# A change to a kernel

A Trainium2 kernel in Tile for eight cores. Each change is traced through the code before it is run; then its result is given, and at the end why.

## The inputs

From the reference program:

~~~python
D_MODEL = 1024
BATCH = 1
SEQ = 2048
DEPTH = 2
HEAD_DIM = 64
ATTN_W = D_MODEL // 2
N_Q_HEADS = ATTN_W // HEAD_DIM
N_KV_HEADS = N_Q_HEADS // 4
GQA_GROUP = N_Q_HEADS // N_KV_HEADS
KV_W = N_KV_HEADS * HEAD_DIM
CONV_W = D_MODEL // 4
CONV_HEADS = CONV_W // HEAD_DIM
CONV_K = 3
FFT_W = D_MODEL // 4
FFT_GROUP_DIM = 64
FFT_GROUPS = FFT_W // FFT_GROUP_DIM
MIX_W = ATTN_W + CONV_W + FFT_W
IN_SIZES = (ATTN_W, KV_W, KV_W, ATTN_W, CONV_W, CONV_W, CONV_W, CONV_W, FFT_W, FFT_W)
IN_W = sum(IN_SIZES)
GRID_W = 64
ROPE_THETA = 10000.0
ROPE_HALF = HEAD_DIM // 2
Q_BLOCK = 128
RMS_EPS = 1e-6
LN_EPS = 1e-5
DEEPNORM_ALPHA = (2 * DEPTH) ** 0.25
DEEPNORM_BETA = (8 * DEPTH) ** -0.25
ADA_SCALE = 0.1
kernel_name = "hybrid_parallel_heads_deepnorm_encoder"
_drawn_inputs = setup_float32
def setup_float32(seed: int = 0) -> dict:
    key = jax.random.key(0)
    ks = jax.random.split(key, 12)
    f32 = jnp.float32
    x = jax.random.normal(ks[0], (BATCH, SEQ, D_MODEL), f32)
    c = jax.random.normal(ks[1], (BATCH, D_MODEL), f32)
    w_ada = jax.random.normal(ks[2], (DEPTH, D_MODEL, 3 * D_MODEL), f32) * (D_MODEL ** -0.5) * ADA_SCALE
    b_ada = jax.random.normal(ks[3], (DEPTH, 3 * D_MODEL), f32) * 0.01
    w_in = jax.random.normal(ks[4], (DEPTH, D_MODEL, IN_W), f32) * (D_MODEL ** -0.5)
    q_gain = 1.0 + 0.05 * jax.random.normal(ks[5], (DEPTH, HEAD_DIM), f32)
    k_gain = 1.0 + 0.05 * jax.random.normal(ks[6], (DEPTH, HEAD_DIM), f32)
    conv_w = jax.random.normal(ks[7], (DEPTH, CONV_K, CONV_W), f32) * (CONV_K ** -0.5)
    f_mix = jax.random.normal(ks[8], (DEPTH, FFT_GROUPS, FFT_GROUP_DIM, FFT_GROUP_DIM), f32) * (FFT_GROUP_DIM ** -0.5)
    w_out = jax.random.normal(ks[9], (DEPTH, MIX_W, D_MODEL), f32) * (MIX_W ** -0.5) * DEEPNORM_BETA
    ln_g = 1.0 + 0.05 * jax.random.normal(ks[10], (DEPTH, D_MODEL), f32)
    ln_b = 0.01 * jax.random.normal(ks[11], (DEPTH, D_MODEL), f32)
    return {"x": x, "c": c, "w_ada": w_ada, "b_ada": b_ada, "w_in": w_in,
            "q_gain": q_gain, "k_gain": k_gain, "conv_w": conv_w, "f_mix": f_mix,
            "w_out": w_out, "ln_g": ln_g, "ln_b": ln_b}
def setup_float32(seed=0):
    import zlib
    import numpy as np
    out = dict(_drawn_inputs(seed))
    spreads = {}
    factors = {'b_ada': 8.0, 'q_gain': 8.0, 'k_gain': 8.0, 'ln_b': 3.952}
    for name, (base, spread) in spreads.items():
        noise = np.random.default_rng([zlib.crc32(name.encode()), seed]).standard_normal(out[name].shape)
        drawn = base * np.exp(spread * noise) if base else spread * noise
        out[name] = __import__('jax').numpy.asarray(drawn.astype(out[name].dtype))
    for name, factor in factors.items():
        out[name] = (out[name] * factor).astype(out[name].dtype)
    return out
def setup_inputs():
    return {k: jnp.asarray(v).astype(jnp.bfloat16) for k, v in setup_float32(0).items()}
~~~

## The kernel

This version passes the check below.

~~~python
import numpy as np
import ml_dtypes
import concourse.bass as bass
from concourse import mybir
BF = mybir.dt.bfloat16
F16 = mybir.dt.float16
F32 = mybir.dt.float32
ALU = mybir.AluOpType
ACTF = mybir.ActivationFunctionType
AX = mybir.AxisListType
G8 = [list(range(8))]
SEQ, D = 2048, 1024
ALPHA = float(4 ** 0.25)
def input_shard_spec():
    eight = ("core_a", "core_b", "hbm")
    return {"x": (None, eight, None), "w_ada": (None, None, eight)}
def _tables():
    inv = 1.0 / (10000.0 ** (np.arange(0, 32, 2, dtype=np.float64) / 32))
    s = np.arange(SEQ)
    ra = (s // 64)[:, None] * inv
    ca = (s % 64)[:, None] * inv
    cos = np.concatenate([np.cos(ra), np.cos(ra), np.cos(ca), np.cos(ca)], 1)
    sin = np.concatenate([-np.sin(ra), np.sin(ra), -np.sin(ca), np.sin(ca)], 1)
    rope = np.stack([cos, sin], 1).reshape(8, 2, 128, 2, 64).transpose(0, 2, 1, 3, 4)
    rope = np.ascontiguousarray(rope.reshape(8, 128, 256)).astype(np.float32)
    n = np.arange(SEQ)
    dft = np.empty((8, 128, 16, 512), np.float32)
    for r in range(8):
        k = np.arange(256) + 256 * r
        ang = 2 * np.pi * ((n[:, None] * k[None, :]) % SEQ) / SEQ
        m = np.concatenate([np.cos(ang), np.sin(ang)], 1) / np.sqrt(SEQ)
        dft[r] = m.reshape(8, 2, 128, 512).transpose(2, 1, 0, 3).reshape(128, 16, 512)
    dft = dft.reshape(8, 128, 16 * 512).astype(ml_dtypes.bfloat16)
    c = np.arange(64)
    ang = 2 * np.pi * ((c[:, None] * c[None, :]) % 64) / 64
    chan = np.zeros((2, 128, 128), np.float32)
    for i in range(2):
        sl = slice(64 * i, 64 * i + 64)
        chan[0, sl, sl] = np.cos(ang) / 8 * 0.5
        chan[1, sl, sl] = -np.sin(ang) / 8 * 0.5
    chan = np.ascontiguousarray(chan.transpose(1, 0, 2)).reshape(128, 256).astype(ml_dtypes.bfloat16)
    mask = np.zeros((8, 128, 2, 8), np.float32)
    for r in range(8):
        if r > 0:
            mask[r, :, 0, r - 1] = 1
        if r < 7:
            mask[r, :, 1, r + 1] = 1
    mask = mask.reshape(8, 128, 16)
    ident = np.eye(128, dtype=np.float32)
    return rope, dft, chan, mask, ident
def kernel(tc, ins, outs):
    nc = tc.nc
    out = outs[0]
    rope_np, dft_np, chan_np, mask_np, ident_np = _tables()
    rope_d = nc.inline_tensor(rope_np, name="c_rope")
    dft_d = nc.inline_tensor(dft_np, name="c_dft")
    chan_d = nc.inline_tensor(chan_np, name="c_chan")
    mask_d = nc.inline_tensor(mask_np, name="c_mask")
    idb_d = nc.inline_tensor(ident_np.astype(ml_dtypes.bfloat16), name="c_idb")
    idh_d = nc.inline_tensor(ident_np.astype(np.float16), name="c_idh")
    pid = nc.sync.partition_id()
    with (
        tc.sbuf_pool(name="cst", bufs=1) as cst,
        tc.sbuf_pool(name="wk", bufs=2) as wk,
        tc.psum_pool(name="pm", bufs=2) as pm_,
        tc.psum_pool(name="ps", bufs=2) as ps_,
        tc.psum_pool(name="po", bufs=1) as po_,
        tc.psum_pool(name="pb", bufs=1) as pb_,
    ):
        def mm(dtype=F32, shape=(128, 2, 512)):
            return pm_.tile(list(shape), dtype, tag="mm", name="mm")
        def sm(dtype=F32, shape=(128, 512)):
            return ps_.tile(list(shape), dtype, tag="s2", name="sm")
        def pb(dtype=F32, shape=(128, 512)):
            return pb_.tile(list(shape), dtype, tag="pb", name="pb")
        def one(big, dtype=F32, shape=(128, 512)):
            return mm(dtype, shape) if big else pb(dtype, shape)
        xs = [cst.tile([128, D], BF, name=f"x0_{rt}") for rt in range(2)]
        cT = cst.tile([128, 8], BF, name="cT")
        wada = [cst.tile([128, 8, 384], BF, name=f"wada{l}", tag="wada") for l in range(2)]
        idb = cst.tile([128, 128], BF, name="idb")
        idh = cst.tile([128, 128], F16, name="idh")
        bc = cst.tile([60, 128], BF, name="bc")
        rope = cst.tile([128, 2, 2, 64], F32, name="rope")
        mask = cst.tile([128, 2, 8], F32, name="mask")
        gains = cst.tile([128, 2, 2, 64], BF, name="gains")
        COLS = [(512, 768), (2304, 2560), (1280, 1536), (1792, 2048), (0, 512), (768, 1280), (2048, 2304), (2560, 2816), (1536, 1792)]
        win = [[cst.tile([128, 8, b - a], BF, name=f"win{l}_{i}", tag=f"win{i}") for i, (a, b) in enumerate(COLS)] for l in range(2)]
        wout = [cst.tile([128, 8, D], BF, name=f"wout{l}", tag="wout") for l in range(2)]
        dft = cst.tile([128, 16, 512], BF, name="dft")
        chan = cst.tile([128, 2, 128], BF, name="chan")
        fm = cst.tile([128, 2, 2, 128], BF, name="fm")
        lng = [cst.tile([128, D], BF, name=f"lng{l}", tag="lng") for l in range(2)]
        lnb = [cst.tile([128, D], BF, name=f"lnb{l}", tag="lnb") for l in range(2)]
        lds, gates_ld = [], []
        SYNC = mybir.DependencyInfo(mybir.DependencyClass.Sync, mybir.DependencyReason.DATA)
        def ld(out, in_, **kw):
            d = nc.sync.dma_start(out=out, in_=in_, **kw)
            if gates_ld:
                tc.add_manual_dep(d.ins, gates_ld[0].ins.name, SYNC, reason="the modulation exchange goes first")
            if len(lds) >= 3:
                tc.add_manual_dep(d.ins, lds[-3].ins.name, SYNC, reason="keep the DMA queues short")
            lds.append(d)
            return d
        lda = nc.scalar.dma_start
        lda(out=cT[:], in_=ins["c"].rearrange("o (j p) -> p (o j)", p=128), allow_slow_non_contiguous=True)
        lda(out=idb[:], in_=idb_d[:, :])
        lda(out=bc[0:48, :], in_=ins["b_ada"].rearrange("l (t p) -> (l t) p", p=128))
        lda(out=bc[48:60, :], in_=ins["conv_w"].rearrange("l j (t p) -> (l j t) p", p=128))
        lda(out=idh[:], in_=idh_d[:, :])
        ld(out=wada[0][:], in_=ins["w_ada"][0].rearrange("(j p) n -> p j n", p=128))
        for rt in range(2):
            ld(out=xs[rt][:], in_=ins["x"][0, rt * 128:(rt + 1) * 128, :])
        wv = [ins["w_in"][l].rearrange("(j p) n -> p j n", p=128) for l in range(2)]
        def load_w(l, idx):
            for i in idx:
                a, b = COLS[i]
                ld(out=win[l][i][:], in_=wv[l][:, :, a:b])
        ld(out=rope[:].rearrange("p a b c -> p (a b c)"), in_=rope_d[bass.ds(pid, 1), :, :].rearrange("o p f -> p (o f)"))
        load_w(0, [0, 1])
        for l in range(2):
            for i, nm in enumerate(("q_gain", "k_gain")):
                lda(out=gains[:, l, i, :], in_=ins[nm][l:l + 1, :].partition_broadcast(128).rearrange("p o f -> p (o f)"))
        warm = cst.tile([128, 1], F32, name="warm")
        nc.vector.memset(warm[:], 0.0)
        nc.scalar.activation(warm[:], warm[:], ACTF.Exp)
        mhalf = cst.tile([128, 16], F32, name="mhalf")
        nc.vector.memset(mhalf[:], -0.5)
        ones = cst.tile([128, 128], BF, name="ones")
        nc.vector.memset(ones[:], 1.0)
        def load_out(l):
            for i in range(2):
                ld(out=wout[l][:, 4 * i:4 * i + 4, :], in_=ins["w_out"][l, 512 * i:512 * i + 512, :].rearrange("(j p) n -> p j n", p=128))
            ld(out=lng[l][:], in_=ins["ln_g"][l:l + 1, :].partition_broadcast(128).rearrange("p o f -> p (o f)"))
            ld(out=lnb[l][:], in_=ins["ln_b"][l:l + 1, :].partition_broadcast(128).rearrange("p o f -> p (o f)"))
        def load_rest():
            load_w(0, [2, 3, 4])
            ld(out=mask[:].rearrange("p a b -> p (a b)"), in_=mask_d[bass.ds(pid, 1), :, :].rearrange("o p f -> p (o f)"))
            load_w(0, [5, 6, 7, 8])
            ld(out=chan[:].rearrange("p a b -> p (a b)"), in_=chan_d[:, :])
            nc.gpsimd.memset(fm[:], 0.0)
            for l in range(2):
                for g in range(4):
                    po = 64 * (g % 2)
                    ld(out=fm[po:po + 64, l, g // 2, po:po + 64], in_=ins["f_mix"][l, g])
            dftv = dft_d[bass.ds(pid, 1), :, :].rearrange("o p f -> p (o f)").rearrange("p (a b) -> p a b", b=512)
            for i in range(4):
                ld(out=dft[:, 4 * i:4 * i + 4, :], in_=dftv[:, 4 * i:4 * i + 4, :])
            ld(out=wada[1][:], in_=ins["w_ada"][1].rearrange("(j p) n -> p j n", p=128))
            load_out(0)
        modm = cst.tile([128, 2, 3], F32, name="modm")
        moda = [cst.tile([128, 8, 3], F32, name=f"moda{l}") for l in range(2)]
        mod = [cst.tile([128, 24], F32, name=f"mod{l}") for l in range(2)]
        bct = cst.tile([128, 60], F32, name="bct")
        def modulation(l):
            pmod = sm(F32, (128, 3))
            for t in range(3):
                for j in range(8):
                    nc.tensor.matmul(pmod[:, t:t + 1], wada[l][:, j, t * 128:(t + 1) * 128], cT[:, j:j + 1],
                                     start=(j == 0), stop=(j == 7))
            gates_ld.append(nc.vector.tensor_copy(modm[:, l, :], pmod[:]))
            if l == 0:
                pbt = pb(BF, (128, 60))
                nc.tensor.transpose(pbt[:, :], bc[:, :], idb[0:60, 0:60])
                nc.vector.tensor_copy(bct[:], pbt[:])
            with tc.collective(replica_groups=G8, shared_outs=[moda[l][:]], sems=1) as cc:
                i1 = cc.remote_dma_broadcast_einops(moda[l][:], modm[:, l, :], remote_sem=cc.sems[0], repeat="R p f -> S p R f")
                cc.wait_inc(cc.sems[0], i1, acquire=[moda[l][:]])
        def modulation_use(l):
            nc.vector.tensor_tensor(out=mod[l][:].rearrange("p (r t) -> p r t", t=3), in0=moda[l][:],
                                    in1=bct[:, l * 24:(l + 1) * 24].rearrange("p (r t) -> p r t", t=3), op=ALU.add)
            nc.vector.tensor_scalar(out=mod[l][:, 8:16], in0=mod[l][:, 8:16], scalar1=1.0, scalar2=None, op0=ALU.add)
        def rstd_of(dst, src, scale, eps, n):
            v = wk.tile([128, 16], F32, tag="ve", name="ve", bufs=4)
            nc.vector.tensor_scalar(out=v[:, 0:n], in0=src, scalar1=scale, scalar2=eps, op0=ALU.mult, op1=ALU.add)
            nc.gpsimd.tensor_tensor(out=dst, in0=v[:, 0:n], in1=mhalf[:, 0:n], op=ALU.pow)
        def ln_stats(src):
            st = wk.tile([128, 2, 6], F32, tag="st", name="st", bufs=4)
            mv = wk.tile([128, 2], F32, tag="mv", name="mv", bufs=4)
            rs = wk.tile([128, 1], F32, tag="rs", name="rs", bufs=4)
            for i in range(2):
                nc.vector.bn_stats(out=st[:, i, :], in_=src[:, i * 512:(i + 1) * 512])
            nc.vector.bn_aggr(out=mv[:], in_=st[:])
            rstd_of(rs[:], mv[:, 1:2], 1.0, 1e-5, 1)
            return mv, rs
        def ln_apply(dst, src, st):
            nc.vector.tensor_scalar(out=dst, in0=src, scalar1=st[0][:, 0:1], scalar2=st[1][:, 0:1], op0=ALU.subtract, op1=ALU.mult)
        def merge(*streams):
            todo = []
            for start, period, thunks in streams:
                todo += [(start + i * period, len(todo) + i, f) for i, f in enumerate(thunks)]
            for _, _, f in sorted(todo, key=lambda e: e[:2]):
                f()
        tabs = [cst.tile([128, 2, 2, 2, 64], F16, name=f"tab{l}") for l in range(2)]
        def rope_tables(l):
            tab = tabs[l]
            for rt in range(2):
                for i in range(2):
                    sc = 0.125 if i == 0 else 1.0
                    nc.vector.scalar_tensor_tensor(out=tab[:, rt, i, 0, :], in0=rope[:, rt, 0, :], scalar=sc, in1=gains[:, l, i, :],
                                                   op0=ALU.mult, op1=ALU.mult)
                    gsw = gains[:, l, i, :].rearrange("p (h s f) -> p h s f", h=2, s=2)[:, :, ::-1, :]
                    tv = tab[:, rt, i, 1, :].rearrange("p (h s f) -> p h s f", h=2, s=2)
                    rv = rope[:, rt, 1, :].rearrange("p (h s f) -> p h s f", h=2, s=2)
                    for h in range(2):
                        nc.vector.scalar_tensor_tensor(out=tv[:, h], in0=rv[:, h], scalar=sc, in1=gsw[:, h], op0=ALU.mult, op1=ALU.mult)
        hT = cst.tile([128, 8, 256], F16, name="hT")
        km = [cst.tile([128, 128], F16, name=f"km{rt}") for rt in range(2)]
        vu = [cst.tile([128, 388], BF, name=f"vu{rt}") for rt in range(2)]
        em = cst.tile([128, 2, 2], BF, name="em")
        vm = [vu[rt][:, 0:132].rearrange("p (g f) -> p g f", g=2) for rt in range(2)]
        um = [vu[rt][:, 132:388] for rt in range(2)]
        KX = [cst.tile([128, 2048], F16, name=f"KX{g}") for g in range(2)]
        QX = [cst.tile([128, 2, 256], F16, name=f"QX{i}") for i in range(2)]
        for rt in range(2):
            nc.gpsimd.memset(vm[rt][:, :, 64:66], 2.0)
        for g in range(2):
            nc.gpsimd.memset(KX[g][64:128, :], 0.0)
            nc.gpsimd.memset(KX[g][64:65, :], 1.0)
            nc.gpsimd.memset(QX[g][64:128], 0.0)
        kraw = cst.tile([128, 2, 2, 64], F32, name="kraw")
        kss = cst.tile([128, 2, 2], F32, name="kss")
        krs = cst.tile([128, 2, 2], F32, name="krs")
        text = cst.tile([128, 2, 258], F32, name="text")
        yT = cst.tile([128, 8, 256], BF, name="yT")
        gf = cst.tile([128, 2, 256], BF, name="gf")
        cbg = cst.tile([128, 2, 256], F32, name="cbg")
        cs = cst.tile([128, 2, 2, 128], BF, name="cs")
        g1 = cst.tile([128, D], BF, name="g1")
        qr = [cst.tile([128, 8, 66], F16, name=f"qr{rt}") for rt in range(2)]
        QA = [cst.tile([128, 4, 128], F16, name=f"QA{rt}") for rt in range(2)]
        ga = [cst.tile([128, 512], BF, name=f"ga{rt}") for rt in range(2)]
        ya = [cst.tile([128, 8, 64], BF, name=f"ya{rt}") for rt in range(2)]
        KAs = [[cst.tile([128, 8, 128], F16, name=f"KA{l}{rt}") for rt in range(2)] for l in range(2)]
        VUs = [[cst.tile([128, 8, 388], BF, name=f"VU{l}{rt}", tag=f"VU{l}0" if rt == 0 else "VUx1") for rt in range(2)] for l in range(2)]
        POB = po_.tile([128, 2, 2, 65], F32, tag="po", name="POB")
        EAs = [cst.tile([128, 8, 2, 2], BF, name=f"EA{l}") for l in range(2)]
        def gate(dst, ps, n):
            th = wk.tile([128, 512], BF, tag="th", name="th")[:, 0:n]
            nc.scalar.activation(th, ps, ACTF.Tanh, scale=0.5)
            nc.vector.scalar_tensor_tensor(out=dst, in0=th, scalar=1.0, in1=ps, op0=ALU.add, op1=ALU.mult)
        def wcols(l, j, a, b):
            for i, (c, d) in enumerate(COLS):
                if c <= a and b <= d:
                    return win[l][i][:, j, a - c:b - c]
        def proj_rows(l, ps, rt, a, b):
            for j in range(8):
                nc.tensor.matmul(ps, hT[:, j, rt * 128:(rt + 1) * 128], wcols(l, j, a, b), start=(j == 0), stop=(j == 7))
        def rows(rt):
            return slice(0, 256) if rt is None else slice(rt * 128, rt * 128 + 128)
        def proj_cols(l, ps, a, rt):
            for j in range(8):
                nc.tensor.matmul(ps, wcols(l, j, a, a + 128), hT[:, j, rows(rt)], start=(j == 0), stop=(j == 7))
        def sumsq(dst, src, nh):
            for h in range(nh):
                jk = wk.tile([128, 64], F32, tag="jk", name="jk")
                nc.scalar.activation(jk[:], src[:, h, :], ACTF.Square, accum_out=dst[:, h:h + 1])
        def rope_apply(dst, xn_, cosv, sinv, pre):
            n = int(np.prod(pre))
            t1 = wk.tile([128, 8, 64], F16, tag="t1", name="t1")[:, 0:n, :]
            t2 = wk.tile([128, 8, 64], F16, tag="t2", name="t2")[:, 0:n, :]
            for a in range(pre[0]) if len(pre) == 2 else [None]:
                m = pre[-1]
                o = 0 if a is None else a * m
                sl = slice(o, o + m)
                ct, sv = cosv(a), sinv(a)
                nc.vector.tensor_tensor(out=t1[:, sl], in0=xn_[:, sl], in1=ct.unsqueeze(1).to_broadcast([128, m, 64]), op=ALU.mult)
                xv = xn_[:, sl].rearrange("p n (h s f) -> p n h s f", h=2, s=2)
                t2v = t2[:, sl].rearrange("p n (h s f) -> p n h s f", h=2, s=2)
                svv = sv.rearrange("p (h s f) -> p h s f", h=2, s=2)
                for h in range(2):
                    nc.vector.tensor_tensor(out=t2v[:, :, h], in0=xv[:, :, h, ::-1, :],
                                            in1=svv[:, h].unsqueeze(1).to_broadcast([128, m, 2, 16]), op=ALU.mult)
            nc.vector.tensor_tensor(out=dst, in0=t1, in1=t2, op=ALU.add)
        def ln_rows(src):
            xn = wk.tile([128, D], F16, tag="xn", name="xn")
            ln_apply(xn[:], src[:], ln_stats(src))
            return xn
        def to_hT(l, rt, xn):
            pt = mm(F16, (128, 2, 1024))
            for j in range(8):
                nc.tensor.transpose(pt[:, j // 4, (j % 4) * 128:(j % 4 + 1) * 128], xn[:, j * 128:(j + 1) * 128], idh[:])
            for j in range(8):
                o = hT[:, j, rt * 128:(rt + 1) * 128]
                i = pt[:, j // 4, (j % 4) * 128:(j % 4 + 1) * 128]
                if j < 4:
                    nc.scalar.activation(o, i, ACTF.Identity, bias=mod[l][:, j:j + 1], scale=mod[l][:, 8 + j:9 + j])
                else:
                    nc.vector.tensor_scalar(out=o, in0=i, scalar1=mod[l][:, 8 + j:9 + j], scalar2=mod[l][:, j:j + 1],
                                            op0=ALU.mult, op1=ALU.add)
        def proj_kv(l, rt, big=False):
            p = one(big)
            proj_rows(l, p[:, 0:256], rt, 512, 768)
            nc.scalar.copy(kraw[:, rt], p[:, 0:128].rearrange("p (g f) -> p g f", g=2))
            sumsq(kss[:, rt], kraw[:, rt], 2)
            rstd_of(krs[:, rt], kss[:, rt], 1.0 / 64, 1e-6, 2)
            nc.scalar.copy(vm[rt][:, :, 0:64], p[:, 128:256].rearrange("p (g f) -> p g f", g=2))
        def proj_u(l, rt, big=False):
            p = one(big)
            proj_rows(l, p[:, 0:256], rt, 2304, 2560)
            nc.scalar.copy(um[rt], p[:, 0:256])
        def k_chain(l, rt):
            kn = wk.tile([128, 2, 64], F16, tag="kn", name="kn")
            kr = wk.tile([128, 128], F16, tag="kr", name="kr")
            nc.vector.tensor_tensor(out=kn[:], in0=kraw[:, rt], in1=krs[:, rt].unsqueeze(2).to_broadcast([128, 2, 64]), op=ALU.mult)
            rope_apply(kr[:].rearrange("p (g f) -> p g f", g=2), kn[:], lambda a: tabs[l][:, rt, 1, 0, :],
                       lambda a: tabs[l][:, rt, 1, 1, :], (2,))
            return kr
        def k_T(rt, kr):
            pk = sm(F16, (128, 128))
            nc.tensor.transpose(pk[:], kr[:], idh[:])
            nc.scalar.copy(km[rt][:], pk[:])
        def conv_edges(l, rt, big=False):
            w = 256 if rt is None else 128
            o = rows(rt)
            pc = [one(big, F32, (128, 2, w)) for _ in range(2)] if big else None
            cu = wk.tile([128, 2, 256], F32, tag="cu", name="cu", bufs=1)
            for i, base in enumerate((1280, 1792)):
                p = pc[i] if big else pb(F32, (128, 2, w))
                for ct in range(2):
                    proj_cols(l, p[:, ct, :], base + ct * 128, rt)
                if i == 0:
                    nc.scalar.copy(cu[:, :, 0:w], p[:])
                else:
                    nc.vector.tensor_tensor(out=text[:, :, 1 + o.start:1 + o.stop], in0=p[:], in1=cu[:, :, 0:w], op=ALU.mult)
            if rt != 0:
                nc.vector.tensor_copy(em[:], text[:, :, 1:257:255])
        pq_ = {}
        def q_proj(l, rt, big=False):
            pq_[rt] = p = one(big)
            proj_rows(l, p[:], rt, 0, 512)
            ss = wk.tile([128, 8], F32, tag="qss", name="qss")
            pq_[rt, 1] = rs = wk.tile([128, 8], F32, tag="qrs", name="qrs")
            sumsq(ss[:], p[:].rearrange("p (n f) -> p n f", n=8), 8)
            rstd_of(rs[:], ss[:], 1.0 / 64, 1e-6, 8)
        def q_norm(l, rt):
            xq = wk.tile([128, 8, 64], F16, tag="xnq", name="xnq")
            nc.vector.tensor_tensor(out=xq[:], in0=pq_[rt][:].rearrange("p (n f) -> p n f", n=8),
                                    in1=pq_[rt, 1][:].unsqueeze(2).to_broadcast([128, 8, 64]), op=ALU.mult)
            rope_apply(qr[rt][:, :, 0:64], xq[:], lambda a: tabs[l][:, rt, 0, 0, :], lambda a: tabs[l][:, rt, 0, 1, :], (8,))
        def q_T(l, rt):
            qp = wk.tile([128, 4, 2, 64], F16, tag="qp", name="qp")
            nc.scalar.copy(qp[:], qr[rt][:, :, 0:64].rearrange("p (g n) f -> p n g f", g=2))
            pqa = sm(F16, (128, 4, 128))
            for p in range(4):
                nc.tensor.transpose(pqa[:, p, :], qp[:, p].rearrange("p a f -> p (a f)"), idh[:])
            nc.scalar.copy(QA[rt][:], pqa[:])
        def exchange_k(l, rt):
            KA = KAs[l][rt]
            with tc.collective(replica_groups=G8, shared_outs=[KA[:]], sems=1) as cc:
                i1 = cc.remote_dma_broadcast_einops(KA[:], km[rt][:], remote_sem=cc.sems[0], repeat="R p f -> S p R f")
                cc.wait_inc(cc.sems[0], i1, acquire=[KA[:]])
        def exchange_vu(l, rt):
            VU, EA = VUs[l][rt], EAs[l]
            with tc.collective(replica_groups=G8, shared_outs=[VU[:], EA[:]][:1 + rt], sems=2) as cc:
                i2 = cc.remote_dma_broadcast_einops(VU[:], vu[rt][:], remote_sem=cc.sems[0], repeat="R p f -> S p R f")
                if rt:
                    i3 = cc.remote_dma_broadcast_einops(EA[:].rearrange("p r a b -> p r (a b)"), em[:].rearrange("p a b -> p (a b)"), remote_sem=cc.sems[1], repeat="R p f -> S p R f")
                cc.wait_inc(cc.sems[0], i2, acquire=[VU[:]])
                if rt:
                    cc.wait_inc(cc.sems[1], i3, acquire=[EA[:]])
        def build_kx(l, rt):
            KAf = KAs[l][rt][:].rearrange("p r f -> p (r f)")
            for g in range(2):
                nc.sync.dma_start(out=KX[g][0:64, rt * 1024:rt * 1024 + 1024], in_=KAf[64 * g:64 * g + 64, :])
        def ga_gate(l, rt, big=False):
            p = one(big)
            proj_rows(l, p[:], rt, 768, 1280)
            gate(ga[rt][:], p[:], 512)
        def cols2(l, base, rt):
            p = pb(F32, (128, 2, 256 if rt is None else 128))
            for ct in range(2):
                proj_cols(l, p[:, ct, :], base + ct * 128, rt)
            return p[:]
        def gate_cols(dst, ps, w):
            th = wk.tile([128, 512], BF, tag="th", name="th")[:, 0:2 * w].rearrange("p (a b) -> p a b", a=2)
            nc.scalar.activation(th, ps, ACTF.Tanh, scale=0.5)
            nc.vector.scalar_tensor_tensor(out=dst, in0=th, scalar=1.0, in1=ps, op0=ALU.add, op1=ALU.mult)
        def gf_gate(l, rt):
            gate_cols(gf[:, :, rows(rt)], cols2(l, 2560, rt), 256 if rt is None else 128)
        gcs = {}
        def gc_gate(l, rt):
            w = 256 if rt is None else 128
            gcs[rt] = gc = wk.tile([128, 512], F32, tag="gc", name="gc", bufs=1)[:, 0:2 * w].rearrange("p (a b) -> p a b", a=2)
            gate_cols(gc, cols2(l, 2048, rt), w)
        def cb_gate(l, rt):
            nc.vector.tensor_tensor(out=cbg[:, :, rows(rt)], in0=cols2(l, 1536, rt), in1=gcs[rt], op=ALU.mult)
        def chan_mats(l):
            pcs = sm(F32, (128, 2, 256))
            for i in range(2):
                nc.tensor.matmul(pcs[:, i, :], chan[:, i, :], fm[:, l].rearrange("p a b -> p (a b)"), start=True, stop=True)
            nc.scalar.copy(cs[:].rearrange("p i c f -> p i (c f)"), pcs[:])
        def fourier(l):
            UA = [VUs[l][rt][:, :, 132:388] for rt in range(2)]
            st = {}
            def acc(ct, part):
                if part == 0:
                    st["p"] = pb()
                for kt in range(4 * part, 4 * part + 4):
                    nc.tensor.matmul(st["p"][:], UA[kt // 8][:, kt % 8, ct * 128:(ct + 1) * 128], dft[:, kt, :], start=(kt == 0), stop=(kt == 15))
                if part == 3:
                    st["ab", ct] = ab = wk.tile([128, 512], BF, tag="ab", name="ab")
                    nc.scalar.copy(ab[:], st["p"][:])
            def mix(ct):
                pf = sm(F32, (128, 256))
                for i in range(2):
                    nc.tensor.matmul(pf[:], cs[:, i, ct, :], st["ab", ct][:, i * 256:(i + 1) * 256], start=(i == 0), stop=(i == 1))
                nc.vector.tensor_tensor(out=yT[:, 6 + ct, :], in0=pf[:], in1=gf[:, ct, :], op=ALU.mult)
            ts = [lambda ct=ct, part=part: acc(ct, part) for ct in range(2) for part in range(4)]
            return ts[:5] + [lambda: mix(0)] + ts[5:] + [lambda: mix(1)]
        def conv(l):
            hm = wk.tile([128, 2, 2, 8], F32, tag="hm", name="hm")
            for sd in range(2):
                nc.gpsimd.tensor_tensor(out=hm[:, sd], in0=EAs[l][:, :, :, 1 - sd].rearrange("p r c -> p c r"),
                                        in1=mask[:, sd, :].unsqueeze(1).to_broadcast([128, 2, 8]), op=ALU.mult)
                nc.vector.tensor_reduce(out=text[:, :, 257 * sd], in_=hm[:, sd], axis=AX.X, op=ALU.add)
            cw = wk.tile([128, 6], F32, tag="cw", name="cw")
            nc.gpsimd.tensor_scalar(out=cw[:], in0=bct[:, 48 + 6 * l:54 + 6 * l], scalar1=0.5, scalar2=0.0, op0=ALU.mult, op1=ALU.add)
            for ct in range(2):
                a = [wk.tile([128, 256], F32, tag=f"cva{j}", name="cva", bufs=1) for j in range(3)]
                for j in range(3):
                    nc.gpsimd.tensor_scalar(out=a[j][:], in0=text[:, ct, j:j + 256], scalar1=cw[:, 2 * j + ct:2 * j + ct + 1], scalar2=0.0,
                                            op0=ALU.mult, op1=ALU.add)
                nc.gpsimd.tensor_tensor(out=a[0][:], in0=a[0][:], in1=a[1][:], op=ALU.add)
                nc.gpsimd.tensor_tensor(out=a[0][:], in0=a[0][:], in1=a[2][:], op=ALU.add)
                nc.gpsimd.tensor_tensor(out=yT[:, 4 + ct, :], in0=a[0][:], in1=cbg[:, ct, :], op=ALU.mult)
        def gate_rows(l):
            for n in range(2):
                pg = pb()
                for j in range(4):
                    dg = wk.tile([128, 128], BF, tag="dg", name="dg", bufs=4)
                    t = 16 + n * 4 + j
                    nc.gpsimd.tensor_scalar(out=dg[:], in0=idb[:], scalar1=mod[l][:, t:t + 1], scalar2=0.0, op0=ALU.mult, op1=ALU.add)
                    nc.tensor.matmul(pg[:, j * 128:(j + 1) * 128], ones[:], dg[:], start=True, stop=True)
                nc.scalar.activation(g1[:, n * 512:(n + 1) * 512], pg[:], ACTF.Copy, bias=1.0)
        def gate_wout(l):
            for j in range(8):
                nc.gpsimd.tensor_tensor(out=wout[l][:, j, :], in0=wout[l][:, j, :], in1=g1[:], op=ALU.mult)
        STEPS = [(0, 0), (0, 1), (1, 0), (1, 1)]
        def pass1(l):
            KAf = [KAs[l][rt][:].rearrange("p r f -> p (r f)") for rt in range(2)]
            pm = {}
            def chunk(s, i, c):
                rt, pp = STEPS[s]
                if s not in pm:
                    pm[s] = [wk.tile([128, 2, 2, 4], F32, tag="pmx", name="pmx", bufs=4), 0]
                p = 2 * pp + i
                s1 = mm()
                for g in range(2):
                    nc.tensor.matmul(s1[:, g, :], QA[rt][64 * g:64 * g + 64, p, :],
                                     KAf[c // 2][64 * g:64 * g + 64, (c % 2) * 512:(c % 2 + 1) * 512], start=True, stop=True)
                nc.vector.tensor_reduce(out=pm[s][0][:, :, i, c], in_=s1[:], axis=AX.X, op=ALU.max)
                pm[s][1] += 1
                if pm[s][1] == 8:
                    for g in range(2):
                        h0 = 4 * g + 2 * pp
                        nc.vector.tensor_reduce(out=qr[rt][:, h0:h0 + 2, 64], in_=pm[s][0][:, g], axis=AX.X, op=ALU.max, negate=True)
            order = [(s, i, c) for h in range(2) for s in range(2) for i in range(2) for c in (2 * h, 2 * h + 1)]
            if l == 0:
                order = [(s, i, c) for s in range(2) for i in range(2) for c in range(4)]
            order += [(s, i, c) for s in range(2, 4) for i in range(2) for c in range(4)]
            return [lambda e=e: chunk(*e) for e in order]
        def pass2(l):
            VA = [VUs[l][rt][:, :, 0:132].rearrange("p r (g f) -> p r g f", g=2) for rt in range(2)]
            st = {}
            def prep(s):
                rt, pp = STEPS[s]
                pqx = sm(F16, (128, 2, 2, 128))
                for g in range(2):
                    for i in range(2):
                        nc.tensor.transpose(pqx[0:65, g, i, :], qr[rt][:, 4 * g + 2 * pp + i, 0:65], idh[:])
                st["qx", s] = qx = QX[s % 2]
                nc.scalar.copy(qx[0:65].rearrange("p g f -> p (g f)"), pqx[0:65].rearrange("p g i f -> p (g i f)"))
            def front(u):
                s, g, kg = u // 16, u // 8 % 2, u % 8
                s2 = ps_.tile([128, 2, 256], F32, tag="s2", name="s2")
                for i in range(2):
                    kt = kg * 2 + i
                    nc.tensor.matmul(s2[:, i, :], KX[g][:, kt * 128:(kt + 1) * 128], st["qx", s][:, g, :], start=True, stop=True)
                st["pT", u] = pT = wk.tile([128, 2, 256], F16, tag="pT", name="pT", bufs=6)
                nc.scalar.activation(pT[:], s2[:], ACTF.Exp)
            def back(u):
                s, g, kg = u // 16, u // 8 % 2, u % 8
                rt, pp = STEPS[s]
                po, pT = POB[:, u // 8 % 2], st.pop(("pT", u))
                for i in range(2):
                    kt = kg * 2 + i
                    for h in range(2):
                        nc.tensor.matmul(po[:, h, :], pT[:, i, h * 128:(h + 1) * 128], VA[kt // 8][:, kt % 8, g, 0:65],
                                         start=(kt == 0 and h == 0), stop=(kt == 15), skip_group_check=True)
                if kg == 7:
                    rl = wk.tile([128, 2], F32, tag="rl", name="rl", bufs=4)
                    nc.vector.reciprocal(rl[:], po[:, :, 64])
                    for i in range(2):
                        h = 4 * g + 2 * pp + i
                        nc.vector.scalar_tensor_tensor(out=ya[rt][:, h, :], in0=po[:, i, 0:64], scalar=rl[:, i:i + 1], in1=ga[rt][:, h * 64:(h + 1) * 64],
                                                       op0=ALU.mult, op1=ALU.mult)
            LAG = 2
            def unit(u):
                if u == 0:
                    prep(0)
                if u < 64:
                    front(u)
                if u >= LAG:
                    back(u - LAG)
                if u % 16 == 14 and u < 62:
                    prep(u // 16 + 1)
            return [lambda u=u: unit(u) for u in range(64 + LAG)]
        def finish(l, rt, dst):
            st = {}
            def f0():
                pt = sm(BF, (128, 4, 128))
                yf = ya[rt][:].rearrange("p h f -> p (h f)")
                for j in range(4):
                    nc.tensor.transpose(pt[:, j, :], yf[:, j * 128:(j + 1) * 128], idb[:])
                nc.scalar.copy(yT[:, 0:4, rt * 128:(rt + 1) * 128], pt[:])
                st["z"] = wk.tile([128, D], F32, tag="z", name="z", bufs=1)
            def f1(n):
                z = st["z"]
                pz = mm(F32, (128, 512))
                sl = slice(n * 512, (n + 1) * 512)
                for j in (4, 5, 6, 7, 0, 1, 2, 3):
                    nc.tensor.matmul(pz[:], yT[:, j, rt * 128:(rt + 1) * 128], wout[l][:, j, sl], start=(j == 4), stop=(j == 3))
                nc.vector.scalar_tensor_tensor(out=z[:, sl], in0=(xs if l == 0 else x1)[rt][:, sl], scalar=ALPHA, in1=pz[:], op0=ALU.mult, op1=ALU.add)
            def f2():
                st["ln"] = ln_stats(st["z"][:])
            def f3():
                zn = wk.tile([128, D], F16, tag="zn", name="zn", bufs=1)
                ln_apply(zn[:], st["z"][:], st["ln"])
                nc.vector.tensor_tensor(out=zn[:], in0=zn[:], in1=lng[l][:], op=ALU.mult)
                nc.vector.tensor_tensor(out=dst[:], in0=zn[:], in1=lnb[l][:], op=ALU.add)
            return [f0, lambda: f1(0), lambda: f1(1), f2, f3]
        def publish(rt):
            for n in range(2):
                ya_ = cst.tile([128, 8, 512], BF, name=f"yall{rt}{n}", tag=("win4", "win5", "dft", "wout")[2 * rt + n])
                with tc.collective(replica_groups=G8, shared_outs=[ya_[:]], sems=1) as cc:
                    i1 = cc.remote_dma_broadcast_einops(ya_[:], xo[rt][:, n * 512:(n + 1) * 512], remote_sem=cc.sems[0], repeat="R p f -> S p R f")
                    cc.wait_inc(cc.sems[0], i1, acquire=[ya_[:]])
                nc.sync.dma_start(out=out[0].rearrange("(r t p) f -> t p r f", p=128, t=2)[rt][:, :, n * 512:(n + 1) * 512], in_=ya_[:])
        x1 = [cst.tile([128, D], F16, name=f"x1_{rt}") for rt in range(2)]
        xo = [cst.tile([128, D], BF, name=f"xo{rt}", tag=f"x0_{rt}") for rt in range(2)]
        modulation(0)
        load_rest()
        xn0 = [ln_rows(xs[rt]) for rt in range(2)]
        for l in range(2):
            rope_tables(l)
        modulation_use(0)
        hold = {}
        def kt_send(l, rt):
            k_T(rt, hold["kr", rt])
            exchange_k(l, rt)
        for rt in range(2):
            to_hT(0, rt, xn0[rt])
        for rt in range(2):
            proj_kv(0, rt, True)
        for rt in range(2):
            hold["kr", rt] = k_chain(0, rt)
        for rt in range(2):
            proj_u(0, rt, True)
        q_proj(0, 0)
        for rt in range(2):
            kt_send(0, rt)
        q_norm(0, 0)
        conv_edges(0, None, True)
        for rt in range(2):
            build_kx(0, rt)
        q_T(0, 0)
        for rt in range(2):
            exchange_vu(0, rt)
        p1, p2 = pass1(0), pass2(0)
        merge(
            (0, 1.25, p1),
            (12.5, 0.625, p2),
            (0.4, 0, [lambda: q_proj(0, 1)]),
            (3.0, 0, [lambda: q_norm(0, 1)]),
            (3.1, 1.3, [lambda: ga_gate(0, 0), lambda: gate_rows(0), lambda: q_T(0, 1), lambda: ga_gate(0, 1), lambda: chan_mats(0),
                        lambda: gf_gate(0, None), lambda: gc_gate(0, None), lambda: cb_gate(0, None)]),
            (13.0, 0, [lambda: load_w(1, range(9))]),
            (14.0, 1.8, fourier(0)),
            (14.5, 0, [lambda: conv(0), lambda: gate_wout(0)]),
            (20.1, 3.0, [lambda: modulation(1), lambda: modulation_use(1)]),
            (34.2, 1.0, finish(0, 0, x1[0])),
            (39.0, 0, [lambda: hold.update(a=ln_rows(x1[0]))]),
            (41.5, 1.0, [lambda: to_hT(1, 0, hold["a"]), lambda: proj_kv(1, 0), lambda: hold.update({("kr", 0): k_chain(1, 0)}),
                         lambda: proj_u(1, 0), lambda: kt_send(1, 0), lambda: q_proj(1, 0), lambda: exchange_vu(1, 0),
                         lambda: q_norm(1, 0), lambda: q_T(1, 0)]),
        )
        f = finish(0, 1, x1[1])
        p1, p2 = pass1(1), pass2(1)
        f[0]()
        f[1]()
        f[2]()
        ga_gate(1, 0)
        f[3]()
        p1[0]()
        f[4]()
        conv_edges(1, 0)
        load_out(1)
        lnb1 = ln_stats(x1[1])
        p1[1]()
        gf_gate(1, 0)
        xn1 = wk.tile([128, D], F16, tag="xn", name="xn")
        ln_apply(xn1[:], x1[1][:], lnb1)
        gc_gate(1, 0)
        cb_gate(1, 0)
        to_hT(1, 1, xn1)
        p1[2]()
        proj_kv(1, 1)
        p1[3]()
        hold["kr", 1] = k_chain(1, 1)
        proj_u(1, 1)
        kt_send(1, 1)
        p1[4]()
        conv_edges(1, 1)
        exchange_vu(1, 1)
        for rt in range(2):
            build_kx(1, rt)
        merge(
            (0, 1.25, p1[5:]),
            (10.0, 0.68, p2),
            (0.4, 0, [lambda: q_proj(1, 1)]),
            (3.0, 0, [lambda: q_norm(1, 1)]),
            (3.1, 1.3, [lambda: gate_rows(1), lambda: q_T(1, 1), lambda: ga_gate(1, 1), lambda: chan_mats(1),
                        lambda: gf_gate(1, 1), lambda: gc_gate(1, 1), lambda: cb_gate(1, 1)]),
            (13.0, 1.8, fourier(1)),
            (12.5, 0, [lambda: conv(1), lambda: gate_wout(1)]),
            (34.2, 1.0, finish(1, 0, xo[0])),
            (42.0, 0, [lambda: publish(0)]),
        )
        for f in finish(1, 1, xo[1]):
            f()
        publish(1)
~~~

## The check

Each version is built for the chip and then run in the instruction-level simulator with its race detector on. The run must end, and the outputs must be finite and agree with the reference within bounds. A version can fail by a data race, a semaphore race, a deadlock, NaN or inf, wrong values, a read of memory that it has not written, or a refusal by the build. The simulator fills memory that was never written with NaN and refuses most reads of bytes that still belong to an earlier tile. Tile gives a tile its slot at its first write; tiles of one tag take their slots in the order in which the code first writes them, while other ready work may be reordered; a deadlock over slots is found when the kernel is built. The race detector takes semaphore waits and drains, with what follows from them, as order. Queue order serves between TensorE's matmuls and transposes, except in the row-tile case below; on another engine it does not order a compute instruction's write after an earlier compute instruction's read, whatever the distance. It also counts as data races, when nothing orders them, two engines on one PSUM bank and 32-partition quadrant, reads included; two matmuls from different row tiles of one tiling mode into one bank and quadrant; and two Pool instructions in which different Q7 cores both read or both write the same 16 partitions, the cores being counted from each operand's start partition. A wait on an engine's compute instruction covers its earlier compute instructions. Most reads of SBUF or PSUM bytes last written under another tensor's name are refused, padding included.

## Change 1, to the kernel above

~~~diff
--- before.py
+++ after.py
@@ -66,12 +66,18 @@
         tc.psum_pool(name="ps", bufs=2) as ps_,
         tc.psum_pool(name="po", bufs=1) as po_,
         tc.psum_pool(name="pb", bufs=1) as pb_,
+        tc.manual_schedule(),
     ):
+        front = [0]
         def mm(dtype=F32, shape=(128, 2, 512)):
             return pm_.tile(list(shape), dtype, tag="mm", name="mm")
         def sm(dtype=F32, shape=(128, 512)):
             return ps_.tile(list(shape), dtype, tag="s2", name="sm")
         def pb(dtype=F32, shape=(128, 512)):
+            if front[0]:
+                front[0] = front[0] % 3 + 1
+                if front[0] > 1:
+                    return sm(dtype, shape)
             return pb_.tile(list(shape), dtype, tag="pb", name="pb")
         def one(big, dtype=F32, shape=(128, 512)):
             return mm(dtype, shape) if big else pb(dtype, shape)
@@ -128,6 +134,8 @@
         nc.vector.memset(mhalf[:], -0.5)
         ones = cst.tile([128, 128], BF, name="ones")
         nc.vector.memset(ones[:], 1.0)
+        def load_ada1():
+            ld(out=wada[1][:], in_=ins["w_ada"][1].rearrange("(j p) n -> p j n", p=128))
         def load_out(l):
             for i in range(2):
                 ld(out=wout[l][:, 4 * i:4 * i + 4, :], in_=ins["w_out"][l, 512 * i:512 * i + 512, :].rearrange("(j p) n -> p j n", p=128))
@@ -139,15 +147,12 @@
             load_w(0, [5, 6, 7, 8])
             ld(out=chan[:].rearrange("p a b -> p (a b)"), in_=chan_d[:, :])
             nc.gpsimd.memset(fm[:], 0.0)
-            for l in range(2):
-                for g in range(4):
-                    po = 64 * (g % 2)
-                    ld(out=fm[po:po + 64, l, g // 2, po:po + 64], in_=ins["f_mix"][l, g])
+            for b in range(2):
+                ld(out=fm[64 * b:64 * b + 64].rearrange("p l a f -> p (l a) f")[:, :, 64 * b:64 * b + 64],
+                   in_=ins["f_mix"].rearrange("l (a b) c d -> b c (l a) d", b=2)[b])
             dftv = dft_d[bass.ds(pid, 1), :, :].rearrange("o p f -> p (o f)").rearrange("p (a b) -> p a b", b=512)
             for i in range(4):
                 ld(out=dft[:, 4 * i:4 * i + 4, :], in_=dftv[:, 4 * i:4 * i + 4, :])
-            ld(out=wada[1][:], in_=ins["w_ada"][1].rearrange("(j p) n -> p j n", p=128))
-            load_out(0)
         modm = cst.tile([128, 2, 3], F32, name="modm")
         moda = [cst.tile([128, 8, 3], F32, name=f"moda{l}") for l in range(2)]
         mod = [cst.tile([128, 24], F32, name=f"mod{l}") for l in range(2)]
@@ -293,7 +298,6 @@
             proj_rows(l, p[:, 0:256], rt, 512, 768)
             nc.scalar.copy(kraw[:, rt], p[:, 0:128].rearrange("p (g f) -> p g f", g=2))
             sumsq(kss[:, rt], kraw[:, rt], 2)
-            rstd_of(krs[:, rt], kss[:, rt], 1.0 / 64, 1e-6, 2)
             nc.scalar.copy(vm[rt][:, :, 0:64], p[:, 128:256].rearrange("p (g f) -> p g f", g=2))
         def proj_u(l, rt, big=False):
             p = one(big)
@@ -302,6 +306,7 @@
         def k_chain(l, rt):
             kn = wk.tile([128, 2, 64], F16, tag="kn", name="kn")
             kr = wk.tile([128, 128], F16, tag="kr", name="kr")
+            rstd_of(krs[:, rt], kss[:, rt], 1.0 / 64, 1e-6, 2)
             nc.vector.tensor_tensor(out=kn[:], in0=kraw[:, rt], in1=krs[:, rt].unsqueeze(2).to_broadcast([128, 2, 64]), op=ALU.mult)
             rope_apply(kr[:].rearrange("p (g f) -> p g f", g=2), kn[:], lambda a: tabs[l][:, rt, 1, 0, :],
                        lambda a: tabs[l][:, rt, 1, 1, :], (2,))
@@ -327,8 +332,12 @@
                 nc.vector.tensor_copy(em[:], text[:, :, 1:257:255])
         pq_ = {}
         def q_proj(l, rt, big=False):
-            pq_[rt] = p = one(big)
+            p = one(big)
             proj_rows(l, p[:], rt, 0, 512)
+            pq_[rt] = q = wk.tile([128, 512], F32, tag="qraw", name="qraw", bufs=1)
+            nc.scalar.copy(q[:], p[:])
+        def q_stat(l, rt):
+            p = pq_[rt]
             ss = wk.tile([128, 8], F32, tag="qss", name="qss")
             pq_[rt, 1] = rs = wk.tile([128, 8], F32, tag="qrs", name="qrs")
             sumsq(ss[:], p[:].rearrange("p (n f) -> p n f", n=8), 8)
@@ -345,20 +354,23 @@
             for p in range(4):
                 nc.tensor.transpose(pqa[:, p, :], qp[:, p].rearrange("p a f -> p (a f)"), idh[:])
             nc.scalar.copy(QA[rt][:], pqa[:])
-        def exchange_k(l, rt):
-            KA = KAs[l][rt]
-            with tc.collective(replica_groups=G8, shared_outs=[KA[:]], sems=1) as cc:
-                i1 = cc.remote_dma_broadcast_einops(KA[:], km[rt][:], remote_sem=cc.sems[0], repeat="R p f -> S p R f")
-                cc.wait_inc(cc.sems[0], i1, acquire=[KA[:]])
-        def exchange_vu(l, rt):
-            VU, EA = VUs[l][rt], EAs[l]
-            with tc.collective(replica_groups=G8, shared_outs=[VU[:], EA[:]][:1 + rt], sems=2) as cc:
-                i2 = cc.remote_dma_broadcast_einops(VU[:], vu[rt][:], remote_sem=cc.sems[0], repeat="R p f -> S p R f")
-                if rt:
-                    i3 = cc.remote_dma_broadcast_einops(EA[:].rearrange("p r a b -> p r (a b)"), em[:].rearrange("p a b -> p (a b)"), remote_sem=cc.sems[1], repeat="R p f -> S p R f")
-                cc.wait_inc(cc.sems[0], i2, acquire=[VU[:]])
-                if rt:
-                    cc.wait_inc(cc.sems[1], i3, acquire=[EA[:]])
+        class Exchange:
+            def __init__(self, l, ks, vs):
+                self.l, self.ks, self.vs = l, ks, vs
+                self.bufs = [KAs[l][rt][:] for rt in ks] + [VUs[l][rt][:] for rt in vs] + ([EAs[l][:]] if 1 in vs else [])
+                self.cm = tc.collective(replica_groups=G8, shared_outs=self.bufs, sems=len(self.bufs))
+                self.cc = self.cm.__enter__()
+            def send(self):
+                cc, l = self.cc, self.l
+                src = [km[rt][:] for rt in self.ks] + [vu[rt][:] for rt in self.vs]
+                incs = [cc.remote_dma_broadcast_einops(d, m, remote_sem=cc.sems[i], repeat="R p f -> S p R f")
+                        for i, (d, m) in enumerate(zip(self.bufs, src))]
+                if 1 in self.vs:
+                    incs.append(cc.remote_dma_broadcast_einops(EAs[l][:].rearrange("p r a b -> p r (a b)"), em[:].rearrange("p a b -> p (a b)"),
+                                                               remote_sem=cc.sems[len(incs)], repeat="R p f -> S p R f"))
+                for i, inc in enumerate(incs):
+                    cc.wait_inc(cc.sems[i], inc, acquire=[self.bufs[i]])
+                self.cm.__exit__(None, None, None)
         def build_kx(l, rt):
             KAf = KAs[l][rt][:].rearrange("p r f -> p (r f)")
             for g in range(2):
@@ -433,9 +445,9 @@
                     nc.gpsimd.tensor_scalar(out=dg[:], in0=idb[:], scalar1=mod[l][:, t:t + 1], scalar2=0.0, op0=ALU.mult, op1=ALU.add)
                     nc.tensor.matmul(pg[:, j * 128:(j + 1) * 128], ones[:], dg[:], start=True, stop=True)
                 nc.scalar.activation(g1[:, n * 512:(n + 1) * 512], pg[:], ACTF.Copy, bias=1.0)
-        def gate_wout(l):
-            for j in range(8):
-                nc.gpsimd.tensor_tensor(out=wout[l][:, j, :], in0=wout[l][:, j, :], in1=g1[:], op=ALU.mult)
+        def gate_wout(l, eng, js):
+            for j in js:
+                eng.tensor_tensor(out=wout[l][:, j, :], in0=wout[l][:, j, :], in1=g1[:], op=ALU.mult)
         STEPS = [(0, 0), (0, 1), (1, 0), (1, 1)]
         def pass1(l):
             KAf = [KAs[l][rt][:].rearrange("p r f -> p (r f)") for rt in range(2)]
@@ -546,84 +558,99 @@
             rope_tables(l)
         modulation_use(0)
         hold = {}
-        def kt_send(l, rt):
+        for rt in range(2):
+            to_hT(0, rt, xn0[rt])
+        ex = Exchange(0, [0, 1], [])
+        for rt in range(2):
+            proj_kv(0, rt, True)
+        q_proj(0, 0)
+        for rt in range(2):
+            hold["kr", rt] = k_chain(0, rt)
+        front[0] = 1
+        proj_u(0, 0)
+        for rt in range(2):
             k_T(rt, hold["kr", rt])
-            exchange_k(l, rt)
-        for rt in range(2):
-            to_hT(0, rt, xn0[rt])
-        for rt in range(2):
-            proj_kv(0, rt, True)
-        for rt in range(2):
-            hold["kr", rt] = k_chain(0, rt)
-        for rt in range(2):
-            proj_u(0, rt, True)
-        q_proj(0, 0)
-        for rt in range(2):
-            kt_send(0, rt)
+        ex.send()
+        q_stat(0, 0)
+        proj_u(0, 1)
+        conv_edges(0, None, True)
         q_norm(0, 0)
-        conv_edges(0, None, True)
         for rt in range(2):
             build_kx(0, rt)
+        ex = Exchange(0, [], [0, 1])
         q_T(0, 0)
-        for rt in range(2):
-            exchange_vu(0, rt)
+        ex.send()
+        def front_off():
+            front[0] = 0
         p1, p2 = pass1(0), pass2(0)
         merge(
             (0, 1.25, p1),
+            (12.4, 0, [front_off]),
             (12.5, 0.625, p2),
-            (0.4, 0, [lambda: q_proj(0, 1)]),
-            (3.0, 0, [lambda: q_norm(0, 1)]),
-            (3.1, 1.3, [lambda: ga_gate(0, 0), lambda: gate_rows(0), lambda: q_T(0, 1), lambda: ga_gate(0, 1), lambda: chan_mats(0),
+            (0.1, 0, [lambda: q_proj(0, 1), load_ada1, lambda: load_out(0)]),
+            (2.6, 0, [lambda: q_stat(0, 1)]),
+            (6.4, 0, [lambda: q_norm(0, 1)]),
+            (9.0, 0, [lambda: q_T(0, 1)]),
+            (1.4, 1.25, [lambda: ga_gate(0, 0), lambda: gate_rows(0), lambda: ga_gate(0, 1), lambda: chan_mats(0),
                         lambda: gf_gate(0, None), lambda: gc_gate(0, None), lambda: cb_gate(0, None)]),
             (13.0, 0, [lambda: load_w(1, range(9))]),
-            (14.0, 1.8, fourier(0)),
-            (14.5, 0, [lambda: conv(0), lambda: gate_wout(0)]),
-            (20.1, 3.0, [lambda: modulation(1), lambda: modulation_use(1)]),
+            (13.5, 1.8, fourier(0)),
+            (14.5, 0, [lambda: conv(0), lambda: gate_wout(0, nc.gpsimd, range(4))]),
+            (15.0, 3.0, [lambda j=j: gate_wout(0, nc.vector, [j]) for j in range(4, 8)]),
+            (20.1, 5.0, [lambda: modulation(1), lambda: modulation_use(1)]),
             (34.2, 1.0, finish(0, 0, x1[0])),
             (39.0, 0, [lambda: hold.update(a=ln_rows(x1[0]))]),
-            (41.5, 1.0, [lambda: to_hT(1, 0, hold["a"]), lambda: proj_kv(1, 0), lambda: hold.update({("kr", 0): k_chain(1, 0)}),
-                         lambda: proj_u(1, 0), lambda: kt_send(1, 0), lambda: q_proj(1, 0), lambda: exchange_vu(1, 0),
-                         lambda: q_norm(1, 0), lambda: q_T(1, 0)]),
+            (41.5, 1.0, [lambda: to_hT(1, 0, hold["a"]), lambda: proj_kv(1, 0, True), lambda: hold.update({("kr", 0): k_chain(1, 0)}),
+                         lambda: proj_u(1, 0, True), lambda: q_proj(1, 0, True), lambda: hold.update(ex=Exchange(1, [0], [0])),
+                         lambda: (k_T(0, hold["kr", 0]), hold["ex"].send()), lambda: q_stat(1, 0)]),
+            (51.2, 0.6, [lambda: q_norm(1, 0), lambda: q_T(1, 0)]),
         )
         f = finish(0, 1, x1[1])
         p1, p2 = pass1(1), pass2(1)
+        front[0] = 1
         f[0]()
         f[1]()
         f[2]()
+        f[3]()
         ga_gate(1, 0)
-        f[3]()
         p1[0]()
         f[4]()
         conv_edges(1, 0)
         load_out(1)
         lnb1 = ln_stats(x1[1])
+        ex = Exchange(1, [1], [])
         p1[1]()
         gf_gate(1, 0)
         xn1 = wk.tile([128, D], F16, tag="xn", name="xn")
         ln_apply(xn1[:], x1[1][:], lnb1)
         gc_gate(1, 0)
+        to_hT(1, 1, xn1)
         cb_gate(1, 0)
-        to_hT(1, 1, xn1)
+        proj_kv(1, 1)
         p1[2]()
-        proj_kv(1, 1)
-        p1[3]()
+        q_proj(1, 1, True)
         hold["kr", 1] = k_chain(1, 1)
         proj_u(1, 1)
-        kt_send(1, 1)
-        p1[4]()
+        k_T(1, hold["kr", 1])
+        ex.send()
+        q_stat(1, 1)
+        p1[3]()
         conv_edges(1, 1)
-        exchange_vu(1, 1)
+        ex = Exchange(1, [], [1])
+        ex.send()
         for rt in range(2):
             build_kx(1, rt)
+        q_norm(1, 1)
         merge(
-            (0, 1.25, p1[5:]),
-            (10.0, 0.68, p2),
-            (0.4, 0, [lambda: q_proj(1, 1)]),
-            (3.0, 0, [lambda: q_norm(1, 1)]),
-            (3.1, 1.3, [lambda: gate_rows(1), lambda: q_T(1, 1), lambda: ga_gate(1, 1), lambda: chan_mats(1),
+            (0, 1.25, p1[4:]),
+            (10.9, 0, [front_off]),
+            (11.0, 0.66, p2),
+            (3.0, 0, [lambda: q_T(1, 1)]),
+            (1.0, 1.3, [lambda: gate_rows(1), lambda: ga_gate(1, 1), lambda: chan_mats(1),
                         lambda: gf_gate(1, 1), lambda: gc_gate(1, 1), lambda: cb_gate(1, 1)]),
-            (13.0, 1.8, fourier(1)),
-            (12.5, 0, [lambda: conv(1), lambda: gate_wout(1)]),
+            (12.0, 1.8, fourier(1)),
+            (12.5, 0, [lambda: conv(1), lambda: gate_wout(1, nc.gpsimd, range(4))]),
+            (13.0, 3.0, [lambda j=j: gate_wout(1, nc.vector, [j]) for j in range(4, 8)]),
             (34.2, 1.0, finish(1, 0, xo[0])),
             (42.0, 0, [lambda: publish(0)]),
         )
~~~

### Trace

1. The diff, hunk by hunk.
   - `tc.manual_schedule()` joins the context list. A list `front = [0]` makes `pb()` cycle between PSUM tags `s2` (2 slots) and `pb` (1 slot).
   - `load_ada1` is split from `load_rest`, and `load_out(0)` moves into the first merge. Eight `fm` loads become two.
   - `rstd_of(krs...)` moves from `proj_kv` to `k_chain`.
   - `q_proj` copies PSUM to a new tile `qraw` (F32, 512, bufs=1), and `q_stat` takes the statistics.
   - Class `Exchange` replaces `exchange_k` and `exchange_vu`, opening the collective apart from its send.
   - `gate_wout` takes an engine and a list of j.
   - The driver order and the merge times change.

2. Names. `pass2` defines its own `front(u)`. Does that break `pb`? `pb` and `front_off` close over the list in `kernel`, while the function is local to `pass2`. No clash.

3. `pb` cycle. From 1 the state goes 2 (`sm`), 3 (`sm`), 1 (`pb_`), and repeats. `conv_edges`, `cols2`, `gate_rows` and `proj_u` ask for at most 128×2 KiB, one bank, which both tags hold. PSUM stays at 4+2+1+1 = 8 banks.
   - Can a slot be held while its own holder waits? Each such tile is read inside the thunk that writes it.
   - The exception is `acc` in `fourier`, holding `st["p"]` over four thunks. In layer 0 it starts at 13.5, after `front_off` at 12.4; the last other `pb` user, `cb_gate`, is at 1.4+6·1.25 = 8.9. In layer 1 it starts at 12.0, after 10.9, and `cb_gate` is at 1.0+5·1.3 = 7.5. `mix` uses `sm`, which is read at once.
   - No slot cycle.

4. `mm` slots (2). `conv_edges(0, None, True)` names two tiles before writing, but slots go at first write, and each is read right after its matmuls. `q_proj` formerly held its PSUM until `q_norm`; now `nc.scalar.copy(q[:], p[:])` frees it in the thunk. The big tiles at 42.5 to 45.5 are likewise consumed at once, so pass-1 chunks cannot be blocked.

5. `qraw`, one slot. `q_proj(0,0)` writes; `q_stat(0,0)` and `q_norm(0,0)` read before the merge; `q_proj(0,1)` writes at 0.1, with readers at 2.6 and 6.4. `q_proj(1,0)` is at 45.5, `q_stat` at 48.5 and `q_norm` at 51.2. `q_proj(1,1)` follows that merge. In every case the last reader precedes the next first write.

6. Space, in bytes per partition with 32-byte rounding.
   - Constants: `win` 45056, `wout` and `dft` 32768, VU three tags at 6208 = 18624, KA 8192, KX 8192, `wada` 6144. With the remaining `cst` tiles the sum is 168352.
   - Work pool: `pT` 6144, `z` 4096, `xn` 4096, `cva` 3072 and the others, 40000; `qraw` adds 2048, giving 42048.
   - Total 210400. The Trainium skill's SBUF page gives about 208 KiB usable, 212992. It fits with about 2,400 left.

7. `fm` loads. The source `l (a b) c d -> b c (l a) d` has strides l = 16384 and a = 8192, so (l a) merges as four steps of 8192. Element (l,a) of b is g = 2a+b, matching the old `g // 2`, `g % 2`. The destination takes partitions from dim 0 and merges (l a) at step 128. Off-diagonal zeros come from the earlier memset. Correct.

8. `krs`. `k_chain` now writes it just before `kn` reads it; `kss` was filled in `proj_kv`. Nothing else reads `krs`.

9. `Exchange` indices.
   - `(0,[0,1],[])`: two KA buffers, two sems, two sources.
   - `(0,[],[0,1])`: bufs VU0, VU1, EA, three sems; `zip` stops at two, and EA takes `cc.sems[2]`.
   - `(1,[0],[0])`: KA and VU, two sems.
   - `(1,[1],[])`: one.
   - `(1,[],[1])`: VU and EA, with EA on `sems[1]`.
   - The loop waits every sem once with its own increment and acquires the matching buffer. No wait is lost.

10. Sources before sends. Both `k_T` precede the first send. `proj_u(0,0)`, `proj_u(0,1)` and `conv_edges` precede the second. At 47.5, `vu[0]` is complete from 42.5 and 44.5. `conv_edges(1,1)` fills `em` before the last send. The ones columns come from the 2.0 memset and persist.

11. Open collectives. Is another opened inside one? Between open and send stands compute only: `modulation(1)` at 20.1 precedes the open at 46.5, and `publish` comes later. All cores trace the same order, so no core waits on a send that another places behind its own wait. How the builder treats unrelated instructions between enter and exit is not shown.

12. Remote overwrite. `VUx1` is shared by VU01 and VU11. VU01's readers, `fourier(0)` (last accumulation 27.9) and `back` (to 53.1), are all traced before `Exchange(1, [], [1])`, so the slot can be released before readiness. VU10 and the KA tiles have their own slots.

13. Fixed order against first reads.
    - Layer 0: pass-1 index 7 at 8.75 precedes `prep(0)` at 12.5; index 15 at 18.75 precedes `prep(1)` at 21.25; 28.75 precedes 31.25; 38.75 precedes 41.25. `q_T(0,1)` at 9.0 precedes index 16 at 20.
    - Layer 1: step 0 ends at index 11, k=7, 8.75, before 11.0. Step 1 ends at 13.75 before 20.24; step 2 at 23.75 before 30.8; step 3 at 33.75 before 41.36. `q_T(1,1)` at 3.0 precedes k=12 at 15.
    - p1[0..3] of layer 1 are chunks of `KAs[1][0]` only, sent in the earlier merge.

14. Weights. `load_w(1)` at 13.0 follows the last layer-0 reader at 8.9. `load_out(0)` precedes `gate_wout` at 14.5 and 15 to 24, and `f1` begins at 35.2. Pool takes j 0–3 and Vector 4–7, disjoint, both in SBUF from partition 0. `g1` is written at 2.65. `load_out(1)` follows `f[4]`, the last user of `lng[0]`. `wada[1]` loads after `modulation(0)`. The sync queue reaches these loads after `build_kx(0)`, which waits on an exchange already sent.

15. hT in layer 1. `to_hT(1,1)` writes columns 128–255 before `proj_kv(1,1)`. `conv_edges(1,0)`, `gf_gate`, `gc_gate` and `cb_gate` at rt 0 read columns 0–127, filled at 41.5. `cb_gate` moves after `to_hT` and reads only its own half; `gcs[0]` is still live.

16. PSUM row tiles. Pass 1's g=0 and g=1 go to separate 2 KiB banks; a reused `mm` slot waits for Vector's reduce, which itself waits on the matmuls. Full-row users of `s2` slots are likewise separated by a reader, so no colliding pair appears.

17. Weighing. No fault was found. The riskiest new access is the one-slot `qraw` under fixed order, closed by `q_norm(0, 0)` preceding the merge's `q_proj(0, 1)`. What remains is the builder's handling of split collectives and the roughly 2,400 spare bytes. The forecast is that the version passes.

Verdict before the run: it passes the check (chance of passing: 80 in 100).

### Result

The version passed the check.

## Why change 1 passed

A near version deadlocked:

~~~text
concourse.bass_interp.DeadlockException: Deadlock detected!
Tile pb_622 (needed by I-625, InstMatmult from kernel.py::444) is waiting for a slot of tag 'pb' (without tag= or offset=, a tile's tag is its name) of pool 'pb' (bufs=1); all of that tag's slots are held by pb_553.
Tile win1_5_141 (needed by I-778, InstDMACopy from kernel.py::104) is waiting for a slot of tag 'win5' of pool 'cst' (bufs=1); all of that tag's slots are held by win0_5_132.
If the tiles on a line above must be live at the same time, raise bufs= for their tag or give some of them another tag.
[cut]
~~~

From that version to this one:

~~~diff
--- before.py
+++ after.py
@@ -333,6 +333,8 @@
         pq_ = {}
         def q_proj(l, rt, big=False):
-            pq_[rt] = p = one(big)
+            p = one(big)
             proj_rows(l, p[:], rt, 0, 512)
+            pq_[rt] = q = wk.tile([128, 512], F32, tag="qraw", name="qraw", bufs=1)
+            nc.scalar.copy(q[:], p[:])
         def q_stat(l, rt):
             p = pq_[rt]
~~~

The deciding rule is Tile's slot rule, stated in part in the check: a tile holds its slot from first write to last access, tiles of one tag are first written in code order, and a cycle stops the build; under the fixed order of `tc.manual_schedule()` a write that waits for a slot holds up its engine. The place at risk is `q_proj(0, 1)` at 0.1.

The two `proj_u` calls leave `front[0]` at 3 and conv, on `mm`, does not move it; this call steps it to 1 and so takes tag `pb`, which has one slot. In the near version `pq_[rt]` was that PSUM tile, read until `q_norm(0, 1)` at 6.4.

`ga_gate(0, 0)` at 1.4 takes `s2`. `gate_rows(0)` at 2.65 takes `s2`, then `pb`. The message's line 444 falls on its `ones`/`dg` matmul, so `pb_553` is that `q_proj` tile, the tile of tag `pb` written just before it. TensorE stops there. Pass-1 matmuls at 3.75, 5.0 and 6.25 wait behind it, Vector's reduces wait on those, and `q_norm`, later on Vector, cannot run.

The `win5` line follows: columns 768 to 1280 still have `ga_gate(0, 1)` to come.

`nc.scalar.copy(q[:], p[:])` now ends the PSUM read inside the thunk, and `qraw` lives in SBUF. The first kernel had no `tc.manual_schedule()`, and its times put `q_norm(0, 1)` at 3.0 before the next `pb` user at 3.1.

On a chip. No chip run of this version is shown, and a pass in the simulator leaves that open.

The trace in hindsight. The forecast was right. Step 4 decided it: "formerly held its PSUM until `q_norm`; now `nc.scalar.copy(q[:], p[:])` frees it in the thunk", with step 3's finding that only `acc` holds a slot across thunks. Neither named `gate_rows(0)` as the victim. The space sum recounts to 168352 plus 42048, 210400. The pass settles step 11's doubt, which rested on builder behaviour not printed: this build accepts a collective opened apart from its send. It also settles that the pools fit.

To carry over. When a change fixes the schedule and reroutes a one-slot PSUM tag, follow each tile from first write to last read across the merge times, and check that no other tile of that tag is first written between them.
